# A change to a kernel

A Trainium2 kernel in raw Bass. Each change is traced through the code before it is run; then its result is given, and at the end why.

## The inputs

From the reference program:

~~~python
D_MODEL = 2048
BATCH = 1
SEQ = 256
DEPTH = 2
CHUNK = 64
N_A_LAYERS = DEPTH // 2
N_B_LAYERS = DEPTH - N_A_LAYERS
MEM_LEN = 256
MEM_HEADS = 4
MEM_WIDTH = D_MODEL // 4
MEM_HEAD_DIM = MEM_WIDTH // MEM_HEADS
MAIN_WIDTH = D_MODEL - MEM_WIDTH
SSM_HEAD_DIM = 64
SSM_HEADS = MAIN_WIDTH // SSM_HEAD_DIM
SSM_GROUPS = 4
SSM_STATE = 128
CONV_WIDTH = 4
SSM_CONV_DIM = MAIN_WIDTH + 2 * SSM_GROUPS * SSM_STATE
IN_A_WIDTH = MAIN_WIDTH + SSM_CONV_DIM + SSM_HEADS + MEM_WIDTH
DT_MIN = 1e-3
DT_MAX = 1e-1
ATTN_HEAD_DIM = 64
ATTN_HEADS = MAIN_WIDTH // ATTN_HEAD_DIM
KV_HEADS = 4
WINDOW = 128
WINDOW_CHUNKS = WINDOW // CHUNK
ROPE_THETA = 10000.0
IN_B_WIDTH = MAIN_WIDTH + MEM_WIDTH
KV_WIDTH = 2 * KV_HEADS * ATTN_HEAD_DIM
PEER_HEADS = 8
PEER_KEYS = 128
PEER_EXPERTS = PEER_KEYS * PEER_KEYS
PEER_QUERY_DIM = 128
PEER_TOPK = 16
PEER_BLOCK = 128
DEEPNORM_ALPHA = (2.0 * DEPTH) ** 0.25
DEEPNORM_BETA = (8.0 * DEPTH) ** -0.25
LN_EPS = 1e-5
RMS_EPS = 1e-5
~~~

The reference program's inputs, by name, type and shape:

~~~text
x: float32 [1, 256, 2048]
mem: float32 [1, 256, 2048]
positions: int32 [1, 256]
w_in_a: float32 [1, 2048, 4632]
conv_w: float32 [1, 4, 2560]
conv_b: float32 [1, 2560]
dt_bias: float32 [1, 24]
a_log: float32 [1, 24]
d_skip: float32 [1, 24]
ssm_norm_g: float32 [1, 1536]
w_kv_shared: float32 [2048, 512]
w_in_b: float32 [1, 2048, 2048]
attn_sinks: float32 [1, 24]
w_mem_kv: float32 [2, 2048, 1024]
w_out: float32 [2, 2048, 2048]
ln_g: float32 [2, 2, 2048]
ln_b: float32 [2, 2, 2048]
peer_wq: float32 [2, 2048, 1024]
peer_subkeys: float32 [2, 8, 2, 128, 64]
peer_u: float32 [2, 16384, 2048]
peer_v: float32 [2, 16384, 2048]
~~~

## The kernel

This version passes the check below. Parts that the changes do not touch are left out, as marked.

~~~python
import itertools
import concourse.bass as bass
from concourse import mybir
F32 = mybir.dt.float32
F32R = mybir.dt.float32r
U32 = mybir.dt.uint32
I32 = mybir.dt.int32
BF16 = mybir.dt.bfloat16
ALU = mybir.AluOpType
ACT = mybir.ActivationFunctionType
AX = mybir.AxisListType
P = 128
TOK = 256
NT = TOK // P
D = 2048
KC = D // P
PC = D // 2
RING = 4
QX = 4
CQ = KC // QX
AHEAD = 3
# ... lines 22 to 31 left out
PEER_H = 8
KEYS = 128
TOPK = 16
UNITS = NT * PEER_H
PITCH = TOK + 4
LPAD = CONV_W - 1
ALPHA = 4.0 ** 0.25
EPS = 1e-5
NEG = -3.0e38
MASKED = -1.0e30
S_MEM, S_INA, S_OUT, S_WQ, S_EXP, S_INB = 16, 36, KC, PEER_H, KEYS, 20
# ... lines 43 to 47 left out
P_V0 = P_U0 + 2 * S_EXP
P_INB = P_V0 + 2 * S_EXP
# ... lines 50 to 52 left out
P_V1 = P_U1 + 2 * S_EXP
P_END = P_V1 + 2 * S_EXP
T_MEM = 0
T_INA = T_MEM + S_MEM
T_WQ0 = T_INA + S_INA
T_U0 = T_WQ0 + S_WQ
T_INB = T_U0 + S_EXP
T_WQ1 = T_INB + S_INB
T_U1 = T_WQ1 + S_WQ
R_SINK, R_DTB, R_ALOG, R_END = 0, 24, 48, 72
C_CONVW = R_END
C_CONVB = C_CONVW + XBC_C * CONV_W
C_DSKIP = C_CONVB + XBC_C
C_NORMG = C_DSKIP + MC
C_LN = C_NORMG + MC
# ... lines 68 to 74 stand in the diff
NS = 64
ND = TOK - NS
PAIRS = PEER_H * TOPK // 2
SLOTS = 3
BODY = 4
TRIPS_E = S_EXP // BODY
HEAD_TRIPS = 16
REP_TRIP = 7
WIDE = 8
SPREAD0, SPREAD_END = HEAD_TRIPS * BODY // WIDE, S_EXP // WIDE
QUADS = ND // 4
Q_TRIP = QUADS // (SPREAD_END - SPREAD0)
Q_PIECE = (2, 4, 7, 10, 12, 15)
DOT_PIECE = (2, 5, 8, 10, 13, 15)
GATE_SLAB = tuple((p + 1) // 2 - 1 for p in Q_PIECE)
# ... lines 90 to 100 stand in the diff
SLAB_TRIG, SLAB_VTR, SLAB_SIN, SLAB_ROPE, SLAB_KDUP = 2, 4, 4, 5, 8
ROPES = 2 + MC
def rope_chunk(n):
    return n if n < 2 else n + 2
def ropes_at(k):
    return (0, 1) if k == SLAB_ROPE else (k - SLAB_ROPE + 1,) if SLAB_ROPE < k < SLAB_ROPE + ROPES - 1 else ()
class Chain:
    def __init__(self, eng, sem, settled=None):
        self.settled = settled
        self.eng, self.sem, self.n, self.loop = eng, sem, 0, None
    def value(self):
        if self.loop is None:
            return self.n
        i, start, per, base = self.loop
        return (i - start) * per + (base + self.n)
    def mark(self, ins):
        ins.then_inc(self.sem, 1)
        self.n += 1
# ... lines 119 to 126 left out
    def link(self, ins):
        self.mark(ins)
        self.sync()
# ... lines 130 to 132 left out
    def leave(self, trips):
        _, _, per, base = self.loop
        assert self.n == per, self.n
        self.loop, self.n = None, base + per * trips
def build(nc, dram):
# ... lines 138 to 152 left out
    arena = sb("arena", [P, S_EXP * TOK], F32)
# ... lines 154 to 158 left out
    hring = sb("hring", [P, BODY, ND], F32)
    act_at = at[0]
    act_t = sb("act_t", [P, 2, ND], F32)
    act = sb("act", [P, 2, 2 * TOK], F32R)
    act_l, act_h = act[:, :, 0:TOK], act[:, :, TOK:2 * TOK]
    ffn_dup, ffn_l, ffn_h = act[:, :, 0:NS], act[:, :, NS:NS + ND], act[:, :, NS + ND:NS + 2 * ND]
    hot_at = act_at - (BODY - HOUT) * ND * 4
    at[0] = max(at[0], hot_at + 2 * 2 * 4 * P * 4)
    hot = sb("hot", [P, 2, 2, 4, P], F32, offset=hot_at)
    sel_t = sb("sel_t", [P, 2, ND], F32)
    cross = sb("cross", [P, TOK], F32R)
    iota = sb("iota", [P, P], F32)[:, :]
    par = sb("par", [P, PAR], F32)
    idx = sb("idx", [P, PAIRS], U32)
    hid = sb("hid", [P, PAIRS], F32)
    ident_r = sb("ident_r", [P, P], F32R)[:, :]
# ... lines 175 to 180 stand in the diff
            n *= k
        assert off + n <= S_EXP * TOK
        v = arena[:, off:off + n]
        if dt is not F32:
            v = v.bitcast(dt)
        names = "abcd"[:len(shape)]
        if len(shape) == 1:
            return v
        return v.rearrange(f"p ({' '.join(names)}) -> p {' '.join(names)}",
                           **{c: k for c, k in zip(names[1:], shape[1:])})
    psc = nc.psum_tensor("ps", [P, 8, 512], F32)
    ctxs.append(psc)
    ps = psc.__enter__()
    proj = A(0, S_INA, PITCH)
# ... lines 195 to 229 left out
    xn = A(0, NT, D)
    xt = A(4096, KC, TOK)
    lnst = A(20200, NT, 4, 6)
    lnmv = A(20300, NT, 8)
    qt = A(8192, PEER_H, TOK)
    subk = A(10240, PEER_H, KEYS)
    sc = A(12288, UNITS, 2, KEYS)
    sw = A(16384, 2, 2, KEYS)
    top_v = A(16896, 2, TOPK)
    top_i = A(16928, 2, TOPK, dt=U32)
    top_f = A(16960, 2, TOPK)
    cand = A(16992, 2, TOPK, TOPK)
    best_v = A(17504, TOPK)
    best_i = A(17520, 3, TOPK, dt=U32)
    best_f = A(17568, 2, TOPK)
# ... lines 245 to 251 stand in the diff
    gate_of = A(KEPT * ND, S_EXP - KEPT, ND)
    gbuf = [A(S_EXP * ND + j * D, D) for j in range(SLOTS)]
    xrep = A(S_EXP * ND + SLOTS * D, D)
    vacc, y_tile, low_t = xrep, xrep, gbuf[0]
    gate_s = sel_t[:, 0, 0:PAIRS]
    gate_t = par[:, R_DTB:R_DTB + ND]
    raw_full = [sem(f"raw_full{j}") for j in range(RING)]
    hi_ready, lo_ready, piece_used = sem("hi_ready"), sem("lo_ready"), sem("piece_used")
    evac_done, cross_out, fold_done = sem("evac_done"), sem("cross_out"), sem("fold_done")
    consts_in, l0_in, subk_in, l1_in = (sem(n) for n in ("consts_in", "l0_in", "subk_in", "l1_in"))
    memx_in = [sem(f"memx_in{q}") for q in range(QX)]
    eps_set, ident_loaded = sem("eps_set"), sem("ident_loaded")
    xh_ready, x_ready = sem("xh_ready"), sem("x_ready")
# ... lines 265 to 282 left out
    var_ready, std_ready, rstd_ready = sem("var_ready"), sem("std_ready"), sem("rstd_ready")
    xn0_ready, xn1_ready = sem("xn0_ready"), sem("xn1_ready")
# ... lines 285 to 292 left out
    h_loaded = [sem(f"h_loaded{j}") for j in range(BODY)]
# ... lines 294 to 300 left out
    slot_free, vacc_ready = sem("slot_free"), sem("vacc_ready")
    gs_ready, hid_ready, hidg_ready = sem("gs_ready"), sem("hid_ready"), sem("hidg_ready")
    low_moved, up_moved = sem("low_moved"), sem("up_moved")
# ... lines 304 to 312 left out
    def normalised(layer, g):
        return sum(2 if swa else 1 for swa, _ in (ATT[0] + ATT[1])[:ATT0[layer] + g + 1])
# ... lines 315 to 320 left out
    def _(sp):
        def piece(src, row, p, j, first=False):
            if not first:
# ... lines 324 to 333 left out
        piece(w_in, 0, 0, 0, first=True)
# ... lines 335 to 337 left out
        piece(w_in, 1, 1, 1, first=True)
        load_x("memT", 3)
        piece(w_in, 2, 2, 2, first=True)
        piece(w_in, 3, 3, 3, first=True)
        for dst, name in ((iota, "iota"), (par[:, C_CONVW:C_COLS], "cols")):
            sp.dma_start(dst, dram[name]).then_inc(consts_in, 16)
        sp.dma_start(par[:, 0:R_END], dram["rows"].partition_broadcast(P)).then_inc(consts_in, 16)
# ... lines 345 to 356 left out
        def experts(layer, u0, v0):
            row0 = layer * 2 * S_EXP
# ... lines 359 to 361 left out
            def v_piece(k, n, j):
                sp.wait_ge(lo_ready, k * 2 + (v0 + n - (RING - 1)))
                sp.dma_start(raw[:, j, :], v_in[k + (layer * S_EXP + n // 2), :, n % 2, :]).then_inc(raw_full[j], 16)
# ... lines 365 to 367 left out
            def u_trip(i, stored=()):
                for j in range(BODY):
                    for n in (2 * j, 2 * j + 1):
                        piece(u_in, i * (2 * BODY) + (row0 + n), i * (2 * BODY) + (u0 + n), n % RING)
                    if j in stored:
                        store(i * BODY + (j - 3), j + 1)
            with sp.Fori(0, HEAD_TRIPS) as i:
                u_trip(i)
            u_trip(HEAD_TRIPS, stored=(3,))
            with sp.Fori(HEAD_TRIPS + 1, TRIPS_E) as i:
                u_trip(i, stored=range(BODY))
            for n in range(RING):
                v_piece(0, n, n)
            for k in range(S_EXP - 3, S_EXP):
                store(k, k)
            def v_trip(i, loaded=False, begun=0):
                for j in range(begun // 2, BODY):
                    if loaded:
                        sp.wait_ge(act_ready, i * BODY + (layer * (S_EXP - KEPT) - KEPT + j - BODY + 1))
                        sp.dma_start(hring[:, j, :], h_dram[i * BODY + j, :, :]).then_inc(h_loaded[j], 16)
                    for n in (2 * j, 2 * j + 1):
                        v_piece(i * BODY, n, n % RING)
            v_trip(0, begun=RING)
            for j in range(HOUT):
                sp.wait_ge(h_stored[j], 16 * (layer + 1) * ((S_EXP - KEPT) // HOUT))
            for j in range(BODY):
                sp.dma_start(hring[:, j, :], h_dram[KEPT + j, :, :]).then_inc(h_loaded[j], 16)
            with sp.Fori(1, HEAD_TRIPS + 1) as i:
                v_trip(i)
            with sp.Fori(HEAD_TRIPS + 1, TRIPS_E) as i:
                v_trip(i, loaded=True)
        experts(0, P_U0, P_V0)
        for n in range(RING):
            piece(w_in, P_INB - 4 * S_EXP + n, P_INB + n, n)
        stream(w_in, P_INB - 4 * S_EXP + RING, P_INB + RING, RING)
# ... lines 403 to 408 left out
        stream(w_in, P_INB - 4 * S_EXP + 2 * RING, P_INB + 2 * RING, 2 * (S_INB + S_OUT + S_WQ) - 2 * RING)
# ... lines 410 to 416 left out
    def _(act):
        own = Chain(act, act_own)
        def hi(p, j, first=False):
            if first:
                act.wait_ge(raw_full[j], 16)
            else:
                act.wait_ge(piece_used, p - (RING - 1))
                act.wait_ge(raw_full[j], raw_count(p, j))
            nc.scalar.activation(wh[:, j, :], raw[:, j, :], ACT.Copy).then_inc(hi_ready, 1)
        def raw_count(p, j):
            return (p - j) * (16 // RING) + 16
        def ahead(p0):
            for n in range(AHEAD):
                hi(p0 + n, n)
        def t_stage(p0, t0, n, evac, lead_first=False, done=0, beside=None, last=None):
            def close(k, bank, *pieces):
                take_side(p0, k, bank)
                for q, j in pieces[:1]:
                    hi(q, j)
# ... lines 436 to 439 left out
                for q, j in pieces[1:]:
                    hi(q, j)
            for j in range(done, RING):
                hi(p0 + j, j, first=lead_first)
# ... lines 444 to 456 left out
        def take_side(p0, k, bank, n=TOK):
# ... lines 458 to 463 left out
        def n_stage(p0, n, source):
            with act.Fori(0, n // 2) as i:
                for s in range(2):
                    for e in range(2):
                        hi(i * RING + (p0 + 2 * s + e), 2 * s + e)
# ... lines 469 to 473 left out
        def attention(layer):
            n0 = ATT0[layer]
            def exps(g, swa):
                s = (n0 + g) % 3
                act.wait_ge(negm_ready, n0 + g + 1)
                for u in range(4):
                    keys = with_sink(s, u) if swa else ssb[:, s, u, :]
                    last = nc.scalar.activation(keys, keys, ACT.Exp,
                                                bias=asm[:, s, 1, u:u + 1], accum_out=asm[:, s, 2, u:u + 1])
# ... lines 483 to 487 left out
            for i in range(len(groups) + 3):
# ... lines 489 to 493 left out
                    if i - 2 >= 2:
                        act.wait_ge(o_ready, g - 1)
                    n = 3 * P if groups[i - 2][0] else 2 * TOK
                    nc.scalar.activation(pt[:, g % 2, :, 0:n], ps[:, 4:6, 0:n], ACT.Copy).then_inc(pt_evac, 1)
                if 0 <= i - 3 < len(groups):
                    g = n0 + i - 3
                    swa, c = groups[i - 3]
                    act.wait_ge(o_ready, g + 1)
                    if swa:
                        nc.scalar.activation(cat[:, c, :], ps[:, 6 + g % 2, 0:TOK], ACT.Copy,
                                             scale=1.0 / ALPHA).then_inc(o_evac, 1)
                    else:
                        nc.scalar.activation(cat[:, MC + 2 * c:MC + 2 * c + 2, :],
# ... lines 507 to 528 stand in the diff
                act.wait_ge(xtr_ready, 8 * n + b + 1)
                for c in (2 * b, 2 * b + 1):
                    gain, shift = C_LN + 2 * n * KC + c, C_LN + (2 * n + 1) * KC + c
                    nc.scalar.activation(xt[:, c, :], ps[:, b, (c % 2) * TOK:(c % 2 + 1) * TOK], ACT.Identity,
                                         bias=par[:, shift:shift + 1], scale=par[:, gain:gain + 1])\
                        .then_inc(xta_ready, 1)
                if n < 3:
                    act.wait_ge(xta_ready, 8 * n + 2 * (q + 1))
                    act.wait_ge(xtd_ready, 8 * n + 2 * (q + 1))
                    nc.scalar.activation(xh[:, q * CQ:(q + 1) * CQ, :], xt[:, q * CQ:(q + 1) * CQ, :],
                                         ACT.Copy).then_inc(xh_ready, 1)
        def experts(layer, u0, v0, t0):
            def gelu(k, j):
                j %= 2
                act.wait_ge(fold_done, k + (t0 + 1))
                kept = not isinstance(k, int) or k < KEPT
                if not kept:
                    stores = layer * ((S_EXP - KEPT) // HOUT) + (k - KEPT) // HOUT
# ... lines 547 to 555 left out
            def gate_rows(q):
                act.wait_ge(onehot_ready, q + (layer * QUADS + 1))
                for t in range(4):
                    row1 = hot[:, q % 2, 0, t, :]
                    nc.scalar.activation(row1, row1, ACT.Copy,
                                         scale=gate_t[:, 4 * q + t:4 * q + t + 1])\
# ... lines 562 to 565 left out
            def trip(i, slabs, first=False, spread=False, spread_first=False, exp_at=None, final=False):
                for s in range(slabs):
                    if s == exp_at:
                        softmax_exp()
                    ahead = [] if final and s == slabs - 1 else [2 * s + 2, 2 * s + 3]
                    if first and s == 0:
                        ahead = [0, 1, 2, 3]
                    else:
                        take_side(u0, i * slabs + (s - 1), (s - 1) % 2, ND)
                    for n in ahead[:-1]:
                        hi(i * (2 * slabs) + (u0 + n), n % RING)
                    if not (first and s == 0):
                        gelu(i * slabs + (s - 1), s - 1)
                    for n in ahead[-1:]:
                        hi(i * (2 * slabs) + (u0 + n), n % RING)
# ... lines 581 to 588 left out
            trip(0, BODY, first=True)
# ... lines 590 to 592 left out
            with act.Fori(1, HEAD_TRIPS - 1) as i:
                trip(i, BODY)
            trip(HEAD_TRIPS - 1, BODY, exp_at=2)
            for w in range(2):
                act.wait_ge(selt_ready, layer * 3 + w + 1)
                nc.scalar.activation(sel_t[:, w, :], ps[:, 2 + w, NS:TOK], ACT.Copy).then_inc(selt_evac, 1)
            act.wait_ge(selt_ready, layer * 3 + 3)
            nc.scalar.activation(gate_t, ps[:, 6, NS:TOK], ACT.Copy).then_inc(selt_evac, 1)
# ... lines 601 to 603 left out
            take_side(u0, S_EXP - 1, 1, ND)
            gelu(S_EXP - 1, S_EXP - 1)
            gates_out(QUADS - 1)
            def v_trip(i, kept):
                for s in range(2):
                    for e in range(2):
                        hi(i * RING + (v0 + 2 * s + e), 2 * s + e)
                    if kept:
                        source = h_kept[:, i * 2 + s, :]
                    else:
                        act.wait_ge(act_ready, i * 2 + (layer * (S_EXP - KEPT) - KEPT + s + 1))
                        source = act_t[:, s, :]
                    nc.scalar.activation(ffn_h[:, s, :], source, ACT.Copy).then_inc(acth_ready, 1)
                    nc.scalar.activation(ffn_dup[:, s, :], source[:, 0:NS], ACT.Copy).then_inc(dup_ready, 1)
# ... lines 618 to 621 left out
            last = S_EXP // 2 - 2
# ... lines 623 to 626 left out
            act.wait_ge(slot_free, 2 * PAIRS * (layer + 1))
            nc.scalar.activation(low_t[0:NS, :], vacc[NS:P, :], ACT.Copy).then_inc(low_moved, 1)
            for i in range(last, S_EXP // 2):
                v_trip(i, False)
        high_quarter(0, 0)
        hi(P_MEM, 0, first=True)
        high_quarter(0, 1)
        high_quarter(0, 2)
        hi(P_MEM + 1, 1, first=True)
        high_quarter(0, 3)
        hi(P_MEM + 2, 2, first=True)
        hi(P_MEM + 3, 3, first=True)
        def next_input(half):
            act.wait_ge(piece_used, P_MEM + 2 * S_MEM - 1 + half)
            for q in (2 * half, 2 * half + 1):
# ... lines 642 to 656 left out
        own.mark(nc.scalar.activation(dts[:, 2, :], dts[:, 1, :], ACT.Exp, scale=-1.0))
        nc.scalar.activation(dts[:, 4, 0:24], par[:, R_ALOG:R_ALOG + 24], ACT.Exp).then_inc(dte_ready, 1)
        own.sync()
        nc.scalar.activation(dts[:, 3, :], dts[:, 2, :], ACT.Ln, bias=1.0).then_inc(dtl_ready, 1)
# ... lines 661 to 672 left out
        for h in range(SSM_HEADS):
            s = h % 2
            act.wait_ge(row_ready, h + 1)
            if h >= 2:
                act.wait_ge(m_ready, h - 1)
            bias = (dts[:, 7, h:h + 1], dts[:, 8, h:h + 1], dts[:, 7, 24 + h:25 + h])
            for b in range(3):
                ins = nc.scalar.activation(ex[:, s, b * P:(b + 1) * P], ps[:, 6 + s, b * P:(b + 1) * P], ACT.Exp,
                                           bias=bias[b])
                if b < 2:
                    own.mark(ins)
                else:
                    ins.then_inc(ex_ready, 1)
        for g in range(GROUPS):
            act.wait_ge(y_done, MC)
            if g >= 2:
                act.wait_ge(ms_ready, g - 1)
# ... lines 690 to 696 stand in the diff
        act.wait_ge(o_evac, 2)
        n_stage(P_OUT0, S_OUT, lambda i, s: cat[:, i * 2 + s, :])
        norm(0, P_WQ0, P_WQ0)
        t_stage(P_WQ0, T_WQ0, S_WQ, copy_out(lambda k: qt[:, k, :]), done=AHEAD)
        experts(0, P_U0, P_V0, T_U0)
        norm(1, P_INB, P_INB)
        def beside_inb(k):
            if k == SLAB_SIN:
                act.wait_ge(trig_in, 1)
                nc.scalar.activation(cs[:, :, :], ang[:, 0:2, :], ACT.Sin).then_inc(cossin_ready, 1)
            if k == SLAB_VTR + 1:
                act.wait_ge(vtr1_ready, 1)
                nc.scalar.activation(vn1_mid[0:64, :], ps[0:64, 7, 0:TOK], ACT.Copy).then_inc(vn1_ready, 1)
                nc.scalar.activation(vn1[:, :, :], ps[:, 6, :].rearrange("p (a b) -> p a b", a=2), ACT.Copy)\
# ... lines 711 to 717 left out
        t_stage(P_INB, T_INB, S_INB, copy_out(lambda k: proj1[:, k, :]), done=AHEAD, beside=beside_inb)
# ... lines 719 to 722 left out
        t_stage(P_WQ1, T_WQ1, S_WQ, copy_out(lambda k: qt[:, k, :]), done=AHEAD)
# ... lines 724 to 726 left out
    def _(pe):
# ... lines 728 to 733 left out
        def slab_t(piece, slab, par_, s4, first=False, x_from=None, then=None, lone=False, t0=0):
            if not first:
# ... lines 736 to 754 left out
        def t_stage(p0, t0, n, x_count, closed=True):
            lead = t0 == 0
            for s in range(2):
                if lead and s == 1:
                    pe.wait_ge(ident_ready, 1)
                slab_t(p0 + 2 * s, t0 + s, s, s, first=lead, x_from=QX * (x_count - 1) if s == 0 else None,
# ... lines 761 to 795 left out
        def slab_v(piece, chunk, dup, s):
            pe.wait_ge(actl_ready, chunk + 1)
            pe.wait_ge(dup_ready, dup)
            both, a_h, a_l = act[:, s, 0:2 * NS], ffn_h[:, s, NS:ND], ffn_l[:, s, NS:ND]
            for e in range(2):
                j = 2 * s + e
                pe.wait_ge(lo_ready, piece + (e + 1))
                for q in range(2):
                    w_hi, w_lo = (w[:, j, q * 512:(q + 1) * 512] for w in (wh, wl))
                    split, whole = ps[:, 2 * e + q, :], ps[:, 4 + 2 * e + q, :]
                    mm(split, both, w_hi, False, False, skip_group_check=True)
                    mm(split, both, w_lo, False, False, skip_group_check=True)
                    mm(whole, a_h, w_hi, False, False, skip_group_check=True)
                    mm(whole, a_h, w_lo, False, False, skip_group_check=True)
                    last = mm(whole, a_l, w_hi, False, False, skip_group_check=True)
                last.then_inc(piece_used, 1)
        def v_stage(layer, p0, c0):
            with pe.Fori(0, S_EXP // 2) as i:
# ... lines 814 to 826 stand in the diff
                                                   xn[:, t, (2 * b + c) * P:(2 * b + c + 1) * P], ident)
                last.then_inc(xtr_ready, 1)
        def attention(layer):
            n0, groups = ATT0[layer], ATT[layer]
            def scores(g):
                swa, c = groups[g]
                s = (n0 + g) % 2
                if g >= 2:
                    pe.wait_ge(negm_ready, n0 + g - 1)
                for r in range(2):
                    if swa:
                        rows = slice(64 * r, 64 * r + 64)
                        q, k = proj1[rows, 4 + c, :], kdup[rows, 2 * c // (ATT_HEADS // KV_HEADS), :]
                        mm(ps[:, 2 * s + r, 0:LATE], q[:, P:TOK], k[:, TOK - LATE:TOK], True, True)
# ... lines 841 to 888 left out
        def experts(layer, u0, v0, t0):
            pe.wait_ge(subk_in, 32 * (layer + 1))
            pe.wait_ge(evac_done, t0)
            for b in range(UNITS // 4):
                if b == 3:
                    pe.wait_ge(sc_evac, 4 * layer + 1)
                for u4 in range(4):
                    u = 4 * b + u4
                    t, h = u // PEER_H, u % PEER_H
                    for half in range(2):
                        rows = slice(64 * half, 64 * half + 64)
                        last = mm(ps[:, 2 + 2 * (b % 3) + half, u4 * P:(u4 + 1) * P],
# ... lines 901 to 911 left out
            def trip(i, slabs, first=False, spreads=False):
                for s in range(slabs):
# ... lines 914 to 918 left out
                    slab_t(i * (2 * slabs) + (u0 + 2 * s), i * slabs + (t0 + s), s % 2, s, then=then,
                           lone=first and s == 0, t0=NS)
            def replicate(values):
                mm(ps[:, 7, 0:P], rep, values, True, True).then_inc(rep_ready, 1)
            trip(0, BODY, first=True)
            pe.wait_ge(sc_evac, 4 * (layer + 1))
            for b in range(4):
                for c in range(4):
                    for r in range(2):
                        last = mm(ps[r * NS:(r + 1) * NS, 2 + b, c * P:(c + 1) * P], xt[:, 4 * b + c, 0:NS], ident,
                                  True, True)
                last.then_inc(xr_ready, 1)
            with pe.Fori(1, REP_TRIP) as i:
                trip(i, BODY)
            pe.wait_ge(sidx_ready, layer + 1)
            replicate(idx_f)
            with pe.Fori(REP_TRIP, HEAD_TRIPS) as i:
                trip(i, BODY)
# ... lines 937 to 951 left out
            pe.wait_ge(evac_done, t0 + S_EXP - 1)
            inject(0)
            fold(t0 + S_EXP - 1, 1, NS)
# ... lines 955 to 958 left out
            pe.wait_ge(evac_done, t0 + S_EXP)
            inject(1)
            v_stage(layer, v0, (layer + 1) * S_OUT + layer * S_EXP)
# ... lines 962 to 1080 left out
        n_stage(2, P_OUT1, S_OUT + S_EXP, S_OUT)
# ... lines 1082 to 1086 left out
    def _(pool):
        def gather(rows_of, n, j):
            if n >= SLOTS:
                pool.wait_ge(slot_free, n - (SLOTS - 1))
# ... lines 1091 to 1093 left out
        for layer in range(2):
            base = 2 * PAIRS * layer
            pool.wait_ge(evac_done, (T_U0, T_U1)[layer])
            nc.gpsimd.memset(xx[:, :, :, 0:NS].bitcast(F32), 0.0).then_inc(xz_ready, 1)
            pool.wait_ge(xz_ready, layer + 1)
            pool.wait_ge(idx_ready, layer + 1)
            for j in range(PAIRS):
                gather(u_rows, base + j, j)
            for j in range(PAIRS):
                gather(v_rows, base + PAIRS + j, j)
                if j == SLOTS - 1:
                    pool.wait_ge(slot_free, base + PAIRS)
                    nc.gpsimd.memset(vacc[NS:P, :], 0.0).then_inc(vacc_ready, 1)
                    pool.wait_ge(vacc_ready, layer + 1)
    @block.vector
    def _(dve):
        own = Chain(dve, dve_own, dve_settled)
        v = nc.vector
        def lo(p, j):
            dve.wait_ge(hi_ready, p + 1)
            v.tensor_tensor(wl[:, j, :], raw[:, j, :], wh[:, j, :].bitcast(F32), ALU.subtract).then_inc(lo_ready, 1)
        def ahead(p0):
            for n in range(AHEAD):
                lo(p0 + n, n)
        def split_t(p0, n, done=0):
            if done:
                for j in range(done, RING):
                    lo(p0 + j, j)
            with dve.Fori(1 if done else 0, 2 * n // RING) as i:
                for j in range(RING):
                    lo(i * RING + (p0 + j), j)
# ... lines 1125 to 1127 left out
        def low_quarter(src, n, q):
            part = slice(q * CQ, (q + 1) * CQ)
            dve.wait_ge(xh_ready, QX * n + q + 1)
            v.tensor_tensor(xl[:, part, :], src[:, part, :], xh[:, part, :].bitcast(F32), ALU.subtract)\
                .then_inc(x_ready, 1)
        def act_low(src, chunk, low_of, high_of):
            dve.wait_ge(acth_ready, chunk + 1)
            v.tensor_tensor(low_of, src, high_of.bitcast(F32), ALU.subtract).then_inc(actl_ready, 1)
        def split_n(p0, c0, n, source):
            with dve.Fori(0, n // 2) as i:
                for s in range(2):
                    for e in range(2):
                        lo(i * RING + (p0 + 2 * s + e), 2 * s + e)
                    act_low(source(i, s), i * 2 + (c0 + s), act_l[:, s, :], act_h[:, s, :])
        def attention(layer):
            n0, groups = ATT0[layer], ATT[layer]
            def top(g):
# ... lines 1145 to 1148 left out
                if swa:
                    sink = par[:, R_SINK + 2 * c:R_SINK + 2 * c + 2].unsqueeze(2).broadcast_to([P, 2, 2])
# ... lines 1151 to 1154 left out
                if swa:
                    mask = rcon[:, 3 * P:].unsqueeze(1).broadcast_to([P, 2, SEEN])
                    own.link(v.scalar_tensor_tensor(out=flat[:, :, LATE_AT:EARLY_SINK], in0=ps[:, bank:bank + 2, 0:SEEN],
                                                    scalar=64 ** -0.5, in1=mask, op0=ALU.mult, op1=ALU.add))
                    of = mx.rearrange("p (a b) -> p b a", a=2)
                    own.mark(v.tensor_reduce(of[:, 1, :], flat[:, :, LATE_SINK:EARLY_AT], AX.X, ALU.max))
                    own.link(v.tensor_reduce(of[:, 0, :], flat[:, :, EARLY_AT:EARLY_SINK + 1], AX.X, ALU.max))
                else:
                    own.link(v.tensor_scalar(flat, ps[:, bank:bank + 2, :], MEM_D ** -0.5, None, ALU.mult))
                    own.link(v.tensor_reduce(mx, ssb[:, s, :, :], AX.X, ALU.max))
                v.tensor_scalar(negm, mx, -1.0, None, ALU.mult).then_inc(negm_ready, 1)
            def normalise(g):
# ... lines 1167 to 1171 left out
                own.link(v.reciprocal(den, den))
# ... lines 1173 to 1179 left out
                                ALU.mult).then_inc(pn_ready, 1)
            top(0)
            for g in range(len(groups)):
                if g + 1 < len(groups):
                    top(g + 1)
                normalise(g)
        def att_own(layer, g):
            n = 1 + 2 * SSM_HEADS
            for l, groups in enumerate(ATT):
                for k, (swa, _) in enumerate(groups):
                    n += 3
                    if (l, k) == (layer, g):
                        return n
        def norm(n, p_end, p_next):
# ... lines 1194 to 1202 stand in the diff
                    own.mark(v.bn_stats(out=lnst[:, 1, q, :], in_=ps[:, 4 + q, :]))
                if n % 2:
                    dve.wait_ge(up_moved, n - 1 + half + 1)
                    upper = y_tile[NS:P, half * PC:(half + 1) * PC]
                    own.link(v.tensor_tensor(upper, upper, ps[NS:P, 2 * half:2 * half + 2, :].rearrange("p a b -> p (a b)"),
                                             ALU.add))
                for q in (2 * half, 2 * half + 1):
                    own.mark(v.bn_stats(out=lnst[:, 0, q, :],
                                        in_=y_tile[:, q * 512:(q + 1) * 512] if n % 2 else ps[:, q, :]))
            own.sync()
            for t in range(NT):
# ... lines 1214 to 1229 stand in the diff
                for c in (2 * b, 2 * b + 1):
                    gain, shift = C_LN + 2 * n * KC + c, C_LN + (2 * n + 1) * KC + c
                    v.tensor_scalar(xt[:, c, :], ps[:, b, (c % 2) * TOK:(c % 2 + 1) * TOK], par[:, gain:gain + 1],
                                    par[:, shift:shift + 1], ALU.mult, ALU.add).then_inc(xtd_ready, 1)
                if n < 3 and q >= 1:
                    low_quarter(xt, n + 2, q - 1)
# ... lines 1236 to 1255 stand in the diff
            def dot():
                j = next(at_dot)
                if j == 0:
                    dve.wait_ge(xr_evac, 4 * (layer + 1))
                rows_u = gathered(2 * PAIRS * layer + j)
                v.scalar_tensor_tensor(out=rows_u, in0=rows_u, scalar=1.0, in1=xrep, op0=ALU.mult, op1=ALU.mult,
                                       accum_out=hid[:, j:j + 1]).then_inc(slot_free, 1)
            def unit(i):
                head, tail = i < UNITS, i > 0
                lows = UNIT_LOWS[i] if head else (1, 1, 1, 1, 1, 0, 0)
                dots = UNIT_DOTS[i] if head else (0,) * 7
                done = slice((i - 1) * TOPK, i * TOPK)
                def fill(gap):
                    low(lows[gap])
                    for _ in range(dots[gap]):
# ... lines 1271 to 1284 left out
                if tail:
                    own.mark(v.tensor_copy(best_f, best_i[:, 1:3, :]))
                    own.mark(v.tensor_scalar(sel[:, 2, done], best_v, best_v[:, 0:1], None, ALU.subtract))
# ... lines 1288 to 1305 left out
                if head:
                    own.mark(v.tensor_tensor(cand[:, 0], top_v[:, 0, :].unsqueeze(2).broadcast_to([P, TOPK, TOPK]),
                                             top_v[:, 1, :].unsqueeze(1).broadcast_to([P, TOPK, TOPK]), ALU.add))
# ... lines 1309 to 1311 left out
                if tail:
                    own.mark(v.tensor_reduce(sel[:, 0:2, done], pairs, AX.X, ALU.add))
# ... lines 1314 to 1316 left out
                if head:
# ... lines 1318 to 1320 left out
                    if i == PEER_H:
                        v.scalar_tensor_tensor(out=idx_f, in0=sel[:, 0, 0:P], scalar=float(KEYS), in1=sel[:, 1, 0:P],
                                               op0=ALU.mult, op1=ALU.add).then_inc(sidx_ready, 1)
# ... lines 1324 to 1326 left out
            for i in range(UNITS + 1):
                if i == PEER_H + 2:
                    dve.wait_ge(rep_ready, 2 * layer + 1)
                    if layer:
                        dve.wait_ge(gath_in[(2 * PAIRS - 1) % SLOTS], 16 * ((2 * PAIRS - 1) // SLOTS + 1))
                    own.mark(v.tensor_scalar(idx[0:NS, :], ps[0:NS, 7, 0:PAIRS], float(layer * KEYS * KEYS), None, ALU.add))
                    own.sync()
                    v.tensor_scalar(idx[NS:P, :], ps[NS:P, 7, PAIRS:2 * PAIRS], float(layer * KEYS * KEYS), None,
                                    ALU.add).then_inc(idx_ready, 1)
# ... lines 1336 to 1338 left out
            low(1)
            dve.wait_ge(ge_ready, layer + 1)
            gates = sel[:, 2, :].rearrange("p (u k) -> p u k", k=TOPK)
            own.mark(v.tensor_reduce(gsm[:, 0, :], gates, AX.X, ALU.add))
            low(1)
            own.sync()
            own.link(v.tensor_scalar(gsm[:, 0, :], gsm[:, 0, :], ALPHA, None, ALU.mult))
            own.mark(v.reciprocal(gsm[:, 1, :], gsm[:, 0, :]))
            low(1)
            own.sync()
            v.tensor_tensor(gates, gates, gsm[:, 1, :].unsqueeze(2).broadcast_to([P, UNITS, TOPK]),
# ... lines 1350 to 1366 left out
            for i in range(SPREAD_END - SPREAD0):
                for n in range(2 * WIDE):
                    low(1)
# ... lines 1370 to 1375 left out
            assert next(at_piece) == 2 * S_EXP and next(at_dot) == PAIRS
            dve.wait_ge(slot_free, PAIRS * (2 * layer + 1))
            v.tensor_copy(gsm_s, iota[:, 0:1]).then_inc(hid_ready, 1)
            dve.wait_ge(rep_ready, 2 * layer + 2)
            dve.wait_ge(onehot_ready, (layer + 1) * QUADS)
            own.mark(v.tensor_copy(gate_s[0:NS, :], ps[0:NS, 7, 0:PAIRS]))
            own.sync()
            v.tensor_copy(gate_s[NS:P, :], ps[NS:P, 7, PAIRS:2 * PAIRS]).then_inc(gs_ready, 1)
# ... lines 1384 to 1388 left out
            for k in range(S_EXP):
                s = k % 2
                n = layer * (S_EXP - KEPT) + k - KEPT
                source = h_kept[:, k, :] if k < KEPT else act_t[:, s, :]
                if k >= KEPT:
                    dve.wait_ge(h_loaded[k % BODY], 16 * (n // BODY + 1))
                    dve.wait_ge(actl_ready, c0 + k - 1)
                    v.tensor_tensor(source, hring[:, k % BODY, :], gate_of[:, k - KEPT, :],
                                    ALU.mult).then_inc(act_ready, 1)
                for e in range(2):
                    lo(v0 + 2 * k + e, (2 * k + e) % RING)
                if k >= KEPT:
                    dve.wait_ge(act_ready, n + 1)
                act_low(source, c0 + k, ffn_l[:, s, :], ffn_h[:, s, :])
                if k == ACC_FROM:
                    dve.wait_ge(hidg_ready, layer + 1)
                    dve.wait_ge(gs_ready, layer + 1)
                    own.link(v.tensor_tensor(hid[:, :], hid[:, :], gate_s, ALU.mult))
                    dve.wait_ge(vacc_ready, layer + 1)
                due = min(PAIRS, max(0, k + 1 - ACC_FROM) * PAIRS // (ACC_TO - ACC_FROM + 1))
                for j in range(done, due):
                    m = PAIRS * (2 * layer + 1) + j
                    rows_v = gathered(m)
                    dve.wait_ge(slot_free, m)
# ... lines 1413 to 1421 stand in the diff
        dve.wait_ge(ident_loaded, 16)
        v.tensor_copy(ident_r, ident_in).then_inc(ident_ready, 1)
        low_quarter(in_raw, 0, 2)
        lo(P_MEM + 1, 1)
        low_quarter(in_raw, 0, 3)
        lo(P_MEM + 2, 2)
        lo(P_MEM + 3, 3)
        with dve.Fori(1, 2 * S_MEM // RING) as i:
            for j in range(RING):
                lo(i * RING + (P_MEM + j), j)
        dve.wait_ge(dtwh_ready, 3)
        v.tensor_tensor(dtw_r[:, 0:KC, 1, :], dtw[:, :, :], dtw_r[:, 0:KC, 0, :].bitcast(F32), ALU.subtract).then_inc(dtw_ready, 1)
        low_x(in_raw, 1)
        own.mark(v.memset(lcon[:, 2, :], 1.0 / (GC * P)))
# ... lines 1436 to 1441 left out
        own.mark(v.tensor_scalar(par[:, C_NORMG:C_NORMG + MC], par[:, C_NORMG:C_NORMG + MC], 1.0 / ALPHA, None, ALU.mult))
# ... lines 1443 to 1452 left out
        own.link(v.tensor_tensor(row(0), dt_l, par[:, R_DTB:R_DTB + 24].unsqueeze(1).broadcast_to([P, NT, 24]), ALU.add))
        own.link(v.tensor_tensor(row(0), row(0), dt_h, ALU.add))
        own.link(v.tensor_scalar(dts[:, 9, :], dts[:, 0, :], -1.0, None, ALU.mult))
# ... lines 1456 to 1458 left out
        with dve.Fori(0, 4) as i:
            own.enter(i, 0, FIVE * CONV_W)
            dve.wait_ge(evac_done, i * FIVE + (T_INA + FIVE))
            for k in range(CONV_W):
                own.sync()
                for m in range(FIVE):
                    c = i * FIVE + m
                    src = proj[:, c, k:k + TOK]
                    wk = par[:, bass.ds(c * CONV_W + (C_CONVW + k), 1)]
                    if k == 0:
                        own.mark(v.tensor_scalar(xc[:, c, :], src, wk, par[:, bass.ds(c + C_CONVB, 1)],
                                                 ALU.mult, ALU.add))
                    else:
                        own.mark(v.scalar_tensor_tensor(out=xc[:, c, :], in0=src, scalar=wk, in1=xc[:, c, :],
                                                        op0=ALU.mult, op1=ALU.add))
                for j in (2 * k, 2 * k + 1):
                    lo(i * (2 * BODY) + (P_INA + 2 * XBC_C + j), j % RING)
# ... lines 1476 to 1480 left out
        own.link(v.tensor_tensor(dts[:, 5, :], dts[:, 11, :], dts[:, 3, :], ALU.add))
        own.link(v.tensor_scalar(dts[:, 4, 24:48], dts[:, 4, 0:24], -1.0, None, ALU.mult))
# ... lines 1483 to 1485 left out
        v.tensor_tensor(adt_r[:, 1, :], dts[:, 6, :], adt_r[:, 0, :].bitcast(F32), ALU.subtract).then_inc(adtr_ready, 1)
# ... lines 1487 to 1495 left out
        for b in range(6):
            dve.wait_ge(xst_ready, b + 1)
            for t in range(NT):
                ins = v.tensor_tensor(
# ... lines 1500 to 1511 left out
        def gate_y(c):
            dve.wait_ge(y_ready, 2 * c + 2)
            own.link(v.scalar_tensor_tensor(out=cat[:, c, :], in0=xc[:, c, :],
                                            scalar=par[:, C_DSKIP + c:C_DSKIP + c + 1], in1=ps[:, c % 2, 0:TOK],
                                            op0=ALU.mult, op1=ALU.add))
# ... lines 1517 to 1528 left out
        for g in range(GROUPS):
            dve.wait_ge(rms_ready, g + 1)
            own.link(v.reciprocal(nrm[:, g, :], nrm[:, g, :]))
            for c in range(g * GC, (g + 1) * GC):
                ins = v.scalar_tensor_tensor(out=cat[:, c, :], in0=cat[:, c, :],
                                             scalar=par[:, C_NORMG + c:C_NORMG + c + 1], in1=nrm[:, g, :],
# ... lines 1535 to 1542 left out
        split_t(P_WQ0, S_WQ, done=AHEAD)
        experts(0, P_U0, P_V0, S_OUT)
        norm(1, P_INB, P_INB)
        both, turns, wide = ang[:, 0:2, :], ang[:, 4:6, :], ang[:, 6:8, :]
        angle = ang[:, 3, :].unsqueeze(1).broadcast_to([P, 2, TOK])
        def trig(part):
            if part == 0:
                dve.wait_ge(l1_in, 64)
                own.link(v.tensor_copy(ang[:, 2, :], posi))
                own.link(v.tensor_scalar(ang[:, 3, :], ang[:, 2, :], par[:, C_FREQ:C_FREQ + 1], None, ALU.mult))
                own.mark(v.tensor_scalar(ang[:, 4, :], ang[:, 3, :], 0.15915494309189535, 0.25, ALU.mult, ALU.add))
                own.link(v.tensor_scalar(ang[:, 5, :], ang[:, 3, :], 0.15915494309189535, 0.0, ALU.mult, ALU.add))
            if part == 1:
                own.link(v.tensor_scalar(wide, turns, 12582912.0, None, ALU.add))
                own.link(v.tensor_scalar(turns, wide, -12582912.0, None, ALU.add))
                own.link(v.scalar_tensor_tensor(out=wide, in0=turns, scalar=-6.28125, in1=angle,
                                                op0=ALU.mult, op1=ALU.add))
            if part == 2:
                own.link(v.scalar_tensor_tensor(out=wide, in0=turns, scalar=-0.0019350051879882812, in1=wide,
                                                op0=ALU.mult, op1=ALU.add))
                own.link(v.scalar_tensor_tensor(out=both, in0=turns, scalar=-3.019916050561733e-07, in1=wide,
                                                op0=ALU.mult, op1=ALU.add))
                own.mark(v.tensor_scalar(ang[:, 0, :], ang[:, 0, :], 1.5707963267948966, 3.1415925, ALU.add, ALU.min))
                own.link(v.tensor_scalar(ang[:, 1, :], ang[:, 1, :], 0.0, 3.1415925, ALU.add, ALU.min))
                v.tensor_scalar(both, both, -3.1415925, None, ALU.max).then_inc(trig_in, 1)
        def rope(n):
# ... lines 1569 to 1572 left out
            own.link(v.tensor_tensor(rtmp[:, n % 2, 0, :], proj1[:, c, :], cs[:, 0, :], ALU.mult))
            dve.wait_ge(rot_ready, n + 1)
            own.link(v.tensor_tensor(rtmp[:, n % 2, 1, :], ps[:, 2 + n % 2, 0:TOK], cs[:, 1, :], ALU.mult))
            v.tensor_tensor(proj1[:, c, :], rtmp[:, n % 2, 0, :], rtmp[:, n % 2, 1, :], ALU.add).then_inc(rope_done, 1)
        for p in range(AHEAD, 2 * S_INB):
            lo(P_INB + p, p % RING)
# ... lines 1579 to 1586 left out
        split_n(P_OUT1, S_OUT + S_EXP, S_OUT, lambda i, s: cat[:, i * 2 + s, :])
        norm(2, P_WQ1, P_WQ1)
        split_t(P_WQ1, S_WQ, done=AHEAD)
        experts(1, P_U1, P_V1, 2 * S_OUT + S_EXP)
# ... lines 1591 to 1594 left out
def shape_constants():
# ... lines 1596 to 1613 left out
    rows_rep = (k[:, None] == k[None, :] % NS)
# ... lines 1615 to 1618 left out
def kernel(x, mem, positions, w_in_a, conv_w, conv_b, dt_bias, a_log, d_skip, ssm_norm_g, w_kv_shared, w_in_b,
# ... lines 1620 to 1652 left out
    arrays = {
# ... lines 1654 to 1659 left out
        "subk": np.asarray(peer_subkeys).transpose(0, 2, 4, 1, 3).reshape(2, P, PEER_H, KEYS),
# ... lines 1661 to 1668 left out
    dram["h"] = nc.dram_tensor("h_scratch", (S_EXP, P, ND), F32, kind="Internal").ap()
# ... lines 1670 to 1674 left out
~~~

## The check

Each version is built for the chip and then run in the instruction-level simulator with its race detector on. The run must end, and the outputs must be finite and agree with the reference within bounds. A version can fail by a data race, a semaphore race, a deadlock, NaN or inf, wrong values, a read of memory that it has not written, or a refusal by the build. The simulator fills memory that was never written with NaN and refuses most reads of bytes that still belong to an earlier tile.

## Change 1, to the kernel above

~~~diff
--- before.py
+++ after.py
@@ -68,7 +68,8 @@
 C_FREQ = C_LN + 4 * 2 * KC
 C_COLS = C_FREQ + 1
 R_EPS = C_COLS
-PAR = R_EPS + 2
+R_SPARE, R_EPSLN = R_EPS + 1, R_EPS + 2
+PAR = R_EPS + 3
 K_IDENT, K_IOTA, K_TRI, K_STRICT = 0, 128, 256, 384
 K_ROT, K_DUP, K_MASK = 512, 640, 896
 K_COLS = K_MASK + 512
@@ -90,11 +91,12 @@
 HOUT = 2
 KEPT = HEAD_TRIPS * BODY
 assert Q_TRIP == len(Q_PIECE) and QUADS * 4 == ND
-UNIT_LOWS = [(1, 1, 1, 1, 1, 1, 0)] * PEER_H + [(1, 1, 1, 1, 1, 2, 1), (1, 2, 1, 2, 1, 2, 1)] * (PEER_H // 2)
+UNIT_LOWS = [(1, 1, 1, 1, 1, 1, 0)] * PEER_H + [(1, 1, 1, 1, 1, 1, 1), (1, 2, 1, 2, 1, 1, 1)] * (PEER_H // 2 - 2) + [(1, 1, 1, 1, 1, 2, 1), (1, 2, 1, 2, 1, 2, 1)] * 2
 UNIT_DOTS = [(0,) * 7] * (PEER_H + 2) + [(0, 0, 0, 0, 0, 0, 1)] + [(0, 0, 1, 0, 1, 0, 1)] * 5
-assert sum(map(sum, UNIT_LOWS)) == 2 * (HEAD_TRIPS - 1) * BODY
+assert UNITS // 4 + sum(map(sum, UNIT_LOWS)) == 2 * (HEAD_TRIPS - 1) * BODY
 assert sum(map(sum, UNIT_DOTS)) + len(DOT_PIECE) * (SPREAD_END - SPREAD0) == PAIRS
 ACC_FROM, ACC_TO = 2, 119
+XN_PARTS = ((0, 1), (1, 2), (2, 4))
 LATE, SEEN = TOK - 64, TOK - 64 + P
 LATE_SINK, EARLY_SINK = 0, SEEN + 1
 LATE_AT, EARLY_AT = 1, 1 + LATE
@@ -175,6 +177,7 @@
     ident = ident_r.bitcast(F32)
     assert at[0] <= nc.sbuf_usable_end, at[0]
     epsc = par[:, R_EPS:R_EPS + 1]
+    eps_ln = par[:, R_EPSLN:R_EPSLN + 1]
     def A(off, *shape, dt=F32):
         n = 1
         for k in shape:
@@ -245,7 +248,7 @@
     pick = A(17600, 2 * TOPK, TOPK)
     sel = A(18112, 3, UNITS * TOPK)
     gsm = A(18880, 2, UNITS)
-    gsm_s = par[:, R_EPS + 1:R_EPS + 2]
+    gsm_s = par[:, R_SPARE:R_SPARE + 1]
     rep = A(18944, P)
     idx_f = A(19072, P)
     h_kept = A(0, KEPT, ND)
@@ -507,22 +510,23 @@
                                              ps[:, 6 + g % 2, :].rearrange("p (a b) -> p a b", a=2),
                                              ACT.Copy, scale=1.0 / ALPHA).then_inc(o_evac, 1)
         def norm(n, p_end, p_next):
-            if n < 3:
-                ahead(p_next)
-            if n % 2:
-                for half in range(2):
+            for j in range(AHEAD - 1) if n < 3 else ():
+                hi(p_next + j, j)
+            for half in range(2):
+                if half and n < 3:
+                    hi(p_next + AHEAD - 1, AHEAD - 1)
+                if n % 2:
                     act.wait_ge(piece_used, p_end - 1 + half)
                     nc.scalar.activation(y_tile[NS:P, half * PC:(half + 1) * PC],
                                          ps[0:NS, 2 * half:2 * half + 2, :].rearrange("p a b -> p (a b)"),
                                          ACT.Copy).then_inc(up_moved, 1)
             act.wait_ge(var_ready, n + 1)
-            nc.scalar.activation(lnmv[:, :, 2:3], lnmv[:, :, 1:2], ACT.Sqrt, bias=epsc,
-                                 scale=ALPHA * ALPHA).then_inc(std_ready, 1)
+            nc.scalar.activation(lnmv[:, :, 2:3], lnmv[:, :, 1:2], ACT.Sqrt, bias=eps_ln).then_inc(std_ready, 1)
             act.wait_ge(rstd_ready, n + 1)
-            for b in (0, 2):
-                summed = (y_tile[:, b * 512:(b + 2) * 512] if n % 2
-                          else ps[:, b:b + 2, :].rearrange("p a b -> p (a b)"))
-                nc.scalar.activation(xn[:, 0, b * 512:(b + 2) * 512], summed,
+            for b, e in XN_PARTS:
+                summed = (y_tile[:, b * 512:e * 512] if n % 2
+                          else ps[:, b:e, :].rearrange("p a b -> p (a b)"))
+                nc.scalar.activation(xn[:, 0, b * 512:e * 512], summed,
                                      ACT.Identity, bias=lnmv[:, 0, 4:5], scale=lnmv[:, 0, 3:4]).then_inc(xn0_ready, 1)
             for q in range(QX):
                 b = 2 * q
@@ -690,7 +694,7 @@
             nc.scalar.activation(ysq[:, g % 2, :, :], cat[:, g * GC:(g + 1) * GC, :], ACT.Square).then_inc(ysq_ready, 1)
             act.wait_ge(ms_ready, g + 1)
             if g == 0:
-                act.wait_ge(eps_set, 1)
+                act.wait_ge(eps_set, 2)
             nc.scalar.activation(nrm[:, g, :], ps[:, 2 + g % 2, 0:TOK], ACT.Sqrt, bias=epsc).then_inc(rms_ready, 1)
         attention(0)
         act.wait_ge(cat_ready, 1)
@@ -814,13 +818,11 @@
                 for s in range(2):
                     slab_v(i * RING + (p0 + 2 * s), i * 2 + (c0 + s), i * 2 + (layer * S_EXP + s + 1), s)
         def to_dims(n):
-            pe.wait_ge(xn0_ready, 2 * n + 1)
-            pe.wait_ge(xn1_ready, 2 * n + 1)
             for b in range(8):
-                if b == 2:
-                    pe.wait_ge(xn0_ready, 2 * n + 2)
-                if b == 4:
-                    pe.wait_ge(xn1_ready, 2 * n + 2)
+                for k, (first, _) in enumerate(XN_PARTS):
+                    if b == 2 * first:
+                        pe.wait_ge(xn0_ready, len(XN_PARTS) * n + k + 1)
+                        pe.wait_ge(xn1_ready, len(XN_PARTS) * n + k + 1)
                 for c in range(2):
                     for t in range(NT):
                         last = nc.tensor.transpose(ps[:, b, c * TOK + t * P:c * TOK + (t + 1) * P],
@@ -1194,9 +1196,6 @@
             if n < 3:
                 lo(p_next, 0)
                 lo(p_next + 1, 1)
-            if n % 2:
-                dve.wait_ge(low_moved, n // 2 + 1)
-                own.mark(v.tensor_tensor(y_tile[0:NS, :], vacc[0:NS, :], low_t[0:NS, :], ALU.add))
             for half in range(2):
                 dve.wait_ge(piece_used, p_end - 1 + half)
                 for q in (2 * half, 2 * half + 1):
@@ -1214,16 +1213,15 @@
                 own.mark(v.bn_aggr(out=lnmv[:, t, 0:2], in_=lnst[:, t, :, :].rearrange("p a b -> p (a b)")))
             own.sync()
             v.tensor_scalar(lnmv[:, :, 5:6], lnmv[:, :, 0:1], -1.0, None, ALU.mult).then_inc(var_ready, 1)
+            dve.wait_ge(std_ready, n + 1)
+            own.link(v.reciprocal(lnmv[:, :, 3:4], lnmv[:, :, 2:3]))
+            dve.wait_ge(var_ready, n + 1)
+            v.tensor_tensor(lnmv[:, :, 4:5], lnmv[:, :, 5:6], lnmv[:, :, 3:4], ALU.mult).then_inc(rstd_ready, 1)
+            for b, e in XN_PARTS:
+                v.tensor_scalar(xn[:, 1, b * 512:e * 512], ps[:, 4 + b:4 + e, :].rearrange("p a b -> p (a b)"),
+                                lnmv[:, 1, 0:1], lnmv[:, 1, 3:4], ALU.subtract, ALU.mult).then_inc(xn1_ready, 1)
             if n < 3:
                 lo(p_next + 2, 2)
-            dve.wait_ge(std_ready, n + 1)
-            own.link(v.reciprocal(lnmv[:, :, 3:4], lnmv[:, :, 2:3]))
-            own.link(v.tensor_scalar(lnmv[:, :, 3:4], lnmv[:, :, 3:4], ALPHA, None, ALU.mult))
-            dve.wait_ge(var_ready, n + 1)
-            v.tensor_tensor(lnmv[:, :, 4:5], lnmv[:, :, 5:6], lnmv[:, :, 3:4], ALU.mult).then_inc(rstd_ready, 1)
-            for b in (0, 2):
-                v.tensor_scalar(xn[:, 1, b * 512:(b + 2) * 512], ps[:, 4 + b:6 + b, :].rearrange("p a b -> p (a b)"),
-                                lnmv[:, 1, 0:1], lnmv[:, 1, 3:4], ALU.subtract, ALU.mult).then_inc(xn1_ready, 1)
             for q in range(QX):
                 b = 2 * q + 1
                 dve.wait_ge(xtr_ready, 8 * n + b + 1)
@@ -1236,20 +1234,21 @@
             if n < 3:
                 low_quarter(xt, n + 2, QX - 1)
         def experts(layer, u0, v0, c0):
+            at_piece, at_dot = itertools.count(), itertools.count()
+            def low(n):
+                for _ in range(n):
+                    k = next(at_piece)
+                    lo(u0 + k, k % RING)
             for b in range(UNITS // 4):
                 dve.wait_ge(sc_ready, 4 * layer + b + 1)
                 bank = 2 + 2 * (b % 3)
                 v.tensor_copy(sc[:, 4 * b:4 * b + 4, :, :].rearrange("p u t k -> p t u k"),
                               ps[:, bank:bank + 2, :].rearrange("p t (u k) -> p t u k", u=4)).then_inc(sc_evac, 1)
+                low(1)
             dve.wait_ge(sc_evac, 4 * layer + 4)
             s0, s1 = sw[:, 0], sw[:, 1]
             sums, left = (cand[:, k].rearrange("p a b -> p (a b)") for k in range(2))
             pairs = pick.rearrange("p (w k) a -> p w k a", w=2)
-            at_piece, at_dot = itertools.count(), itertools.count()
-            def low(n):
-                for _ in range(n):
-                    k = next(at_piece)
-                    lo(u0 + k, k % RING)
             def gathered(n):
                 dve.wait_ge(gath_in[n % SLOTS], 16 * (n // SLOTS + 1))
                 return gbuf[n % SLOTS]
@@ -1413,9 +1412,12 @@
                     v.scalar_tensor_tensor(out=vacc, in0=rows_v, scalar=hid[:, j:j + 1], in1=vacc,
                                            op0=ALU.mult, op1=ALU.add).then_inc(slot_free, 1)
                 done = due
+                if k == S_EXP - 2:
+                    dve.wait_ge(low_moved, layer + 1)
+                    own.mark(v.tensor_tensor(y_tile[0:NS, :], vacc[0:NS, :], low_t[0:NS, :], ALU.add))
             assert done == PAIRS
-            dve.wait_ge(slot_free, 2 * PAIRS * (layer + 1))
         v.memset(epsc, EPS).then_inc(eps_set, 1)
+        v.memset(eps_ln, EPS / (ALPHA * ALPHA)).then_inc(eps_set, 1)
         low_quarter(in_raw, 0, 0)
         lo(P_MEM, 0)
         low_quarter(in_raw, 0, 1)
~~~

### Trace

1. Hunks in order.
- `R_SPARE`, `R_EPSLN` and `PAR` change: `par` grows by one column.
- `UNIT_LOWS` is reshaped, its assert gains `UNITS // 4`, and `XN_PARTS = ((0,1),(1,2),(2,4))` is new.
- `eps_ln` is a view of `par`, and `gsm_s` is renamed by column.
- ACT `norm`: the third `hi` moves between the halves, Sqrt takes `eps_ln` with no scale, and `xn[:, 0]` is made in three parts. This touches PSUM banks 0-3 and `xn0_ready`.
- ACT SSM part: `eps_set` is awaited at 2.
- PE `to_dims`: waits are derived from `XN_PARTS`. It writes banks 0-7.
- DVE `norm`: the `y_tile[0:NS]` add leaves, `lo(p_next + 2)` moves later, the multiply by ALPHA goes, and `xn[:, 1]` is made in three parts from banks 4-7.
- DVE `experts`: `low` is defined earlier, with one `low(1)` per score evacuation. The add arrives at `k == S_EXP - 2`, the `slot_free` wait goes, and a second memset increments `eps_set`.

2. Columns. C_CONVW = 72, C_CONVB = 152, C_DSKIP = 172, C_NORMG = 184 and C_LN = 196, so C_FREQ = 324 and R_EPS = 325. The new column is 327. `gate_t` covers 24 to 215 and stays clear of it. The growth is 4 bytes per partition.

3. Arithmetic of the norm. The old value was ALPHA / sqrt(ALPHA² var + EPS). The new one is 1 / sqrt(var + EPS/ALPHA²), which is the same number. Is `eps_ln` written before it is read? ACT passes `act.wait_ge(eps_set, 2)` at g = 0 before any norm, and both memsets increment that semaphore. Without the multiply, `own.link` on the reciprocal still settles column 3 before the `tensor_tensor` and the xn work.

4. Piece counts. Units 0-7 give 48, units 8-11 give 7+9+7+9 = 32, and units 12-15 give 8+10+8+10 = 36. With the four early pieces this totals 120 = 2·15·4. The list has 8+4+4 = 16 entries.

5. Can the early `low(1)` calls block? `lo(u0+3)` needs `hi(u0+3)`, which waits for `piece_used` u0, so PE must run the first slab. PE's only wait inside the score loop is `sc_evac` ≥ 4·layer+1, met by DVE's b = 0. The fourth `low(1)` comes after all four copies, so no cycle forms. PE slabs may now start before scores b = 1..3 are evacuated. The slab banks appear to be 0 and 1 (`take_side(..., (s - 1) % 2, ND)`), while scores use 2-7; the body of `slab_t` is left out.

6. Later points. PE waits for `sidx_ready` before slab 28, so only pieces up to index 55 are used by then. `hi(p)` waits for `p - 3`, so piece 59 is the last that this bound admits. DVE has done 4+48 lows plus at most 7 in unit 8, giving a highest index of 58, which is inside the bound. The `rep_ready` wait at unit 10 needs pieces 0-55, and 68 are done. From the end of unit 11 the totals equal the old ones (84).

7. The moved add. At k = 254 DVE waits for `low_moved` ≥ layer+1. ACT increments that after waiting for `slot_free` ≥ 2·PAIRS·(layer+1), so every accumulation into `vacc` has completed before the add reads it. That covers the removed `slot_free` wait. ACT makes the copy before `v_trip(126)` and needs nothing from DVE past k = 119, so no cycle arises. The `own.mark` is settled by the `own.link` on `upper` before `bn_stats` reads `y_tile`.

8. ACT `norm` order. `hi(p_next+2)` waits for `piece_used` ≥ p_next − 1. ACT's half-0 wait stands only for odd n and is p_end − 1, the same number in the printed call norm(1); for even n the `hi` calls still follow one another with no wait between, so this blocks nothing new.

9. `to_dims`, data side. Transpose step b reads xn columns 256b to 256b+255. Part 0 (columns 0-511) serves b = 0, 1. Part 1 (512-1023) serves b = 2, 3. Part 2 serves b = 4..7. The waits stand at b = 0, 2 and 4 with values 3n+1, 3n+2 and 3n+3, so every read of `xn` follows its write.

10. `to_dims`, destination side. The transposes write `ps[:, b, ...]`, which is bank b. For even n, ACT's source is `ps[:, b:e, :]`: part 0 reads bank 0, part 1 reads bank 1, part 2 reads banks 2 and 3. Is each bank read out before PE overwrites it? Run n = 0:
- b = 0: PE waits for `xn0_ready` ≥ 1 and `xn1_ready` ≥ 1, then writes bank 0. ACT's part 0 is complete, so this is ordered.
- b = 1: `2 * first` is 0, 2 or 4, so no wait is issued. PE writes bank 1. ACT's part 1, which reads bank 1, signals only with `xn0_ready` = 2, and nothing has waited for that.
- b = 2: PE waits for ≥ 2 and writes bank 2. ACT's part 2 reads banks 2 and 3 and signals 3.
- b = 3: no wait, and bank 3 is written. The value 3 is first awaited at b = 4.

11. Was this closed before? Formerly the first part covered banks 0 and 1, and b = 2 waited for `xn0_ready` ≥ 2n+2, meaning banks 2 and 3 were read. That wait is now spread by data columns only. Could another wait close it? The `xn1_ready` increments come from DVE, which waits for nothing of ACT's parts 1 and 2. `rstd_ready` precedes those reads. The `xtr_ready` waits in ACT hold ACT behind PE, not PE behind these reads. The loop body of `to_dims` is printed in full.

12. Timing. Part 0 releases PE just as ACT starts part 1, a 512-column read of bank 1. PE does four 128-column transposes into bank 0 and then writes bank 1. The Trainium skill's PSUM page says that engines touching one bank × quadrant together raise an error instead of being arbitrated, and that semaphores must guard by bank. A part-1 read and a b = 1 write have no order on any schedule. Bank 2 is worse: PE enters it as ACT begins part 2.

13. DVE side. Parts 0-2 read banks 4, 5 and 6-7, and PE reaches bank 4 only after `xn1_ready` ≥ 3n+3, so those are safe. For odd n ACT reads `y_tile`, so the conflict is confined to norms 0 and 2.

14. Weighing. Epsilon, piece counts, the moved add and the bounds in step 6 hold. The certain fault is in norm 0: PE's transposes into banks 1, 2 and 3 are unordered against ACT's reads of `ps[:, 1:2, :]` and `ps[:, 2:4, :]`. Wrong values could follow, but the race detector should report the unordered access first. The forecast is a data race on PSUM.

Verdict before the run: it fails with a data race (chance of passing: 4 in 100).

### Result

The version failed with a data race.

~~~text
PsumBankConflict: PSUM bank conflict (core 0): PE WRITE(ps) and the earlier Activation READ(ps) both use PSUM bank 1, partitions 0-31, and nothing orders them: the earlier instruction is Activation instruction #381 and engine PE is only synchronized with Activation instructions through #380.
Prior Instruction I-1726 : ACT Activation out=[dt.float32@arena_49_set+512:[[32768, 128], [1, 512]]] in=[dt.float32@ps_set+512:[[4096, 128], [1, 512]], dt.float32@arena_49_set+20304:[[32768, 128], [1, 1]], dt.float32@arena_49_set+20303:[[32768, 128], [1, 1]], 0] func=ActivationFunctionType.Identity  update:S[xn0_ready]++1
Current Instruction I-6359 :  PE Matmult out=[dt.float32@ps_set+512:[[4096, 128], [1, 128]]] in=[dt.float32@ident_r_64_set:[[128, 128], [1, 128]], dt.float32@arena_49_set+256:[[32768, 128], [1, 128]]] start_tensor_calc=True stop_tensor_calc=True is_transpose=True tile_size=(128, 128) tile_position=(0, 0) 
~~~

## Trying a fix

Step 10 found this fault: PE's I-6359 is the b = 1 transpose into bank 1, and Activation's I-1726 (#381) is part 1 with update `xn0_ready`; PE is synchronized only through #380, part 0. The repair must await `xn0_ready` by destination bank.

~~~diff
--- before.py
+++ after.py
@@ -821,6 +821,7 @@
             for b in range(8):
                 for k, (first, _) in enumerate(XN_PARTS):
+                    if b == first:
+                        pe.wait_ge(xn0_ready, len(XN_PARTS) * n + k + 1)
                     if b == 2 * first:
-                        pe.wait_ge(xn0_ready, len(XN_PARTS) * n + k + 1)
                         pe.wait_ge(xn1_ready, len(XN_PARTS) * n + k + 1)
                 for c in range(2):
~~~

PE now awaits `xn0_ready` at b = 0, 1 and 2, so banks 0, 1 and 2-3 are read out before they are overwritten, and no data wait comes later than before. `xn1_ready` still reaches 3n+3 before bank 4. ACT's parts need nothing from these transposes, so no cycle forms. No count or space changes. The remaining risk is a hidden second fault, likely where early pieces let slabs start beside score evacuation. Chance of passing: 87 in 100.

The patched version passed the check.

The run confirms that the order of the transposes was the only fault the check could find; it was not run on a chip. The patch cures it. It takes away the overlap of the b = 1 transposes with ACT's part 1 and of the b = 2 and 3 transposes with part 2, which in norms 0 and 2 was the fault itself. Norms 1 and 3 get more order than they need, as ACT reads `y_tile` there. No other printed place needs the mend. The forecast's fear about early slabs guessed at left-out lines.

## Why change 1 failed

The order of two accesses to one PSUM bank must follow the bank being overwritten, whichever columns the transposes read. The message shows the missing order for bank 1. Before the change, part 0 covered banks 0 and 1, and the wait at b = 2 covered the part that read banks 2 and 3. The columns of that part were needed only at b = 4, so the old wait stood where the banks needed it; the change placed the new waits by columns alone.

A chip would be exposed too: the Trainium skill's PSUM page says an overlap raises `PSUM_COLLISION` and spoils reads. Even without overlap in time, PE could overwrite sums not yet read.

The trace in hindsight. The forecast was right; step 10 decided it.

Step 5 is false in "so PE must run the first slab": `hi(u0+3)` waits for `piece_used` ≥ u0, which all pieces before u0 satisfy.

Step 7 is false in "At k = 254" and "`v_trip(126)`": `S_EXP` is `KEYS` = 128, giving k = 126 and trip 62. "needs nothing from DVE past k = 119" is likely false too: trip 61 waits for `act_ready` of k = 123, though the loop before the copy is left out. No cycle follows, since the add comes later.

Step 5 also rests partly on the left-out `slab_t`. The patched version keeps the epsilon, piece-count and moved-add edits and passed, so together they hold in the simulator; no run tested one of them alone.

To carry over. When an evacuation out of PSUM is re-split and its consumer writes back into the same banks, place each wait by the bank about to be overwritten as well as by the columns about to be read.
